# A change to a kernel

A Trainium2 kernel in Tile. Each change is traced through the code before it is run; then its result is given, and at the end why.

## The inputs

From the reference program:

~~~python
D_MODEL = 1024
BATCH = 1
SEQ = 1024
DEPTH = 1
DEC_BATCH = 8
DEC_SEQ = 4
PAST_LEN = 2048
PAGE_SIZE = 128
D_MIX = D_MODEL
D_CONV = D_MIX // 4
CONV_WIDTH = 31
H_HGRN = 4
DK_HGRN = 128
D_HGRN = D_MIX // 2
DV_HGRN = D_HGRN // H_HGRN
HGRN_CHUNK = 64
HEAD_DIM = 64
D_ATTN = D_MIX - D_CONV - D_HGRN
H_ATTN = D_ATTN // HEAD_DIM
KV_HEADS = 2
GROUP = H_ATTN // KV_HEADS
WINDOW = 128
ATTN_BLOCK = 128
NUM_BUCKETS = 32
MAX_DISTANCE = 128
D_FF = 4 * D_MODEL
N_MOD = 6
EPS = 1e-6
IN_SIZES = (D_CONV, D_CONV, H_HGRN * DK_HGRN, H_HGRN * DK_HGRN, D_HGRN, D_HGRN,
            D_ATTN, KV_HEADS * HEAD_DIM, KV_HEADS * HEAD_DIM)
IN_WIDTH = sum(IN_SIZES)
kernel_name = "hymba_conv_hgrn2_swa_adaln_step"
_drawn_inputs = setup_inputs
def setup_inputs(seed: int = 0) -> dict:
    key = jax.random.key(seed)
    ks = jax.random.split(key, 26)
    f32 = jnp.float32
    def nrm(k, shape, scale=1.0):
        return scale * jax.random.normal(k, shape, f32)
    w_buf = min(WINDOW, PAST_LEN)
    return {
        "x_prompt": nrm(ks[0], (BATCH, SEQ, D_MODEL)),
        "x_sample": nrm(ks[1], (DEC_BATCH, DEC_SEQ, D_MODEL)),
        "cache_conv": nrm(ks[2], (DEPTH, DEC_BATCH, CONV_WIDTH - 1, D_CONV), 0.5),
        "state_hgrn": nrm(ks[3], (DEPTH, DEC_BATCH, H_HGRN, DK_HGRN, DV_HGRN), 0.5),
        "cache_swa_k": nrm(ks[4], (DEPTH, DEC_BATCH, w_buf, KV_HEADS, HEAD_DIM)),
        "cache_swa_v": nrm(ks[5], (DEPTH, DEC_BATCH, w_buf, KV_HEADS, HEAD_DIM)),
        "c_prompt": nrm(ks[6], (BATCH, D_MODEL)),
        "c_sample": nrm(ks[7], (DEC_BATCH, D_MODEL)),
        "rel_bias": nrm(ks[8], (NUM_BUCKETS, H_ATTN), 0.5),
        "w_ada": nrm(ks[9], (DEPTH, D_MODEL, N_MOD * D_MODEL), 0.5 * D_MODEL ** -0.5),
        "b_ada": nrm(ks[10], (DEPTH, N_MOD * D_MODEL), 0.02),
        "norm_mix_g": 1 + nrm(ks[11], (DEPTH, D_MODEL), 0.05),
        "w_in": nrm(ks[12], (DEPTH, D_MODEL, IN_WIDTH), D_MODEL ** -0.5),
        "conv_w": nrm(ks[13], (DEPTH, CONV_WIDTH, D_CONV), CONV_WIDTH ** -0.5),
        "conv_b": nrm(ks[14], (DEPTH, D_CONV), 0.02),
        "conv_ln_g": 1 + nrm(ks[15], (DEPTH, D_CONV), 0.05),
        "conv_ln_b": nrm(ks[16], (DEPTH, D_CONV), 0.02),
        "hgrn_lb": nrm(ks[17], (DEPTH, H_HGRN * DK_HGRN), 0.5),
        "hgrn_norm_g": 1 + nrm(ks[18], (DEPTH, DV_HGRN), 0.05),
        "attn_sinks": nrm(ks[19], (DEPTH, H_ATTN), 0.5),
        "w_out": nrm(ks[20], (DEPTH, D_MIX, D_MODEL), D_MIX ** -0.5),
        "norm_mlp_g": 1 + nrm(ks[21], (DEPTH, D_MODEL), 0.05),
        "w_up": nrm(ks[22], (DEPTH, D_MODEL, D_FF), D_MODEL ** -0.5),
        "w_down": nrm(ks[23], (DEPTH, D_FF, D_MODEL), D_FF ** -0.5),
        "final_g": 1 + nrm(ks[24], (D_MODEL,), 0.05),
    }
def setup_inputs(seed=0):
    import zlib
    import numpy as np
    out = dict(_drawn_inputs(seed))
    spreads = {}
    factors = {'rel_bias': 16.349,
     'conv_b': 8.0,
     'conv_ln_g': 8.0,
     'conv_ln_b': 44.129,
     'hgrn_norm_g': 8.0,
     'attn_sinks': 64.0,
     'norm_mlp_g': 4.067}
    for name, (base, spread) in spreads.items():
        noise = np.random.default_rng([zlib.crc32(name.encode()), seed]).standard_normal(out[name].shape)
        drawn = base * np.exp(spread * noise) if base else spread * noise
        out[name] = __import__('jax').numpy.asarray(drawn.astype(out[name].dtype))
    for name, factor in factors.items():
        out[name] = (out[name] * factor).astype(out[name].dtype)
    return out
~~~

## The kernel

This version passes the check below. Parts that the changes do not touch are left out, as marked.

~~~python
from contextlib import ExitStack
import numpy as np
import concourse.bass as bass
import concourse.tile as tile
from concourse import mybir
from concourse.masks import make_identity
from concourse._compat import with_exitstack
F32 = mybir.dt.float32
F32R = mybir.dt.float32r
U8 = mybir.dt.uint8
AF = mybir.ActivationFunctionType
ALU = mybir.AluOpType
AX = mybir.AxisListType
PSUM = bass.MemoryType.PSUM
DRAM = bass.MemoryType.DRAM
P = 128
D = 1024
KD = D // P
NP = 1024
NB = 8
NI = 4
NS = NB * NI
T = NP + NS
CW = 352
NCH = T // CW
SP = NP - 2 * CW
FF = 4096
CONV = 31
EPS = 1e-6
NEG = -1e30
NC = 9
LW = 383
TZ = 32 * 384
# ... lines 34 to 39 left out
):
    nc = tc.nc
    pool = lambda st, **k: st.enter_context(tc.tile_pool(**k))
# ... lines 43 to 60 left out
    tt = nc.vector.tensor_tensor
    vcopy = nc.vector.tensor_copy
    scopy = nc.scalar.copy
    act = nc.scalar.activation
    def psum(src, tag, shape):
        n = int(np.prod(shape[1:]))
        v = src.tile([P, 512], F32, tag=tag, name="ps" + tag)[: shape[0], :n]
        return v.rearrange("p (a b) -> p a b", b=shape[2]) if len(shape) == 3 else v
# ... lines 69 to 71 left out
    def bc3(ap, n):
        return ap.unsqueeze(2).to_broadcast([ap.shape[0], ap.shape[1], n])
    def bcm(ap, n):
        return ap.unsqueeze(1).to_broadcast([ap.shape[0], n, ap.shape[1]])
    def v3(ap, b):
        return ap.rearrange("p (a b) -> p a b", b=b)
    def W(n=T, p=P):
        return wpool.tile([P, T], F32, tag="W", name="W")[:p, :n]
    def H(n=516, p=P):
        return hp.tile([P, 516], F32, tag="H", name="H")[:p, :n]
    def S(n, p=P, tag=None):
        return sm.tile([P, n], F32, tag=tag or f"s{n}", name="s")[:p]
# ... lines 84 to 86 left out
    ident = cp.tile([P, P], F32, name="ident")
    make_identity(nc, ident)
    ones = cp.tile([P, P], F32, name="ones")
    nc.vector.memset(ones, 1.0)
    id32 = cp.tile([P, 32], F32, name="id32")
    for j in range(4):
        nc.vector.tensor_copy(id32[j * 32 : j * 32 + 32, :], ident[j * 32 : j * 32 + 32, j * 32 : j * 32 + 32])
    mhalf = cp.tile([P, 16], F32, name="mhalf")
    nc.vector.memset(mhalf, -0.5)
    big_m = big.tile([P, KD, T], F32, name="big_m")
    hh = big.tile([P, KD, T], F32R, name="hh")
    hl = big.tile([P, KD, T], F32R, name="hl")
    mod = cp.tile([P, 48, 9], F32, name="mod")
    s1 = cp.tile([P, KD, 9], F32, name="s1")
    s2 = cp.tile([P, KD, 9], F32, name="s2")
    xsp = dp.tile([P, KD, T], F32, name="xsp")
    def rms_rstd(rstd, ss, inv):
        nc.gpsimd.tensor_scalar(out=rstd, in0=ss, scalar1=inv, scalar2=EPS, op0=ALU.mult, op1=ALU.add)
        nc.gpsimd.tensor_tensor(out=rstd, in0=rstd, in1=mhalf[: rstd.shape[0], : rstd.shape[1]], op=ALU.pow)
    def ring(parts, n):
        raw = rp.tile([P, D], F32, tag="wr", name="wr")
        v = v3(raw, n)
        for lo, hi, src in parts:
            load(v[:, :, lo:hi], src)
        wh = rp.tile([P, D], F32R, tag="wh", name="wh")
        wl = rp.tile([P, D], F32R, tag="wl", name="wl")
        scopy(wh, raw)
        tt(out=wl, in0=raw, in1=wh.bitcast(F32), op=ALU.subtract)
        return v3(wh, n), v3(wl, n)
    wcol = lambda w, n0, n1: w[0, :, n0:n1].rearrange("(k p) n -> p k n", p=P)
    def gemm(pt, wh, wl, order, rhs, c, first=True, last=True):
        for i, k in enumerate(order):
            a, b = rhs(k, c)
            mm(pt, lhsT=wh[:, k, :], rhs=a, start=(first and i == 0), stop=False)
            mm(pt, lhsT=wh[:, k, :], rhs=b, start=False, stop=False)
            mm(pt, lhsT=wl[:, k, :], rhs=a, start=False, stop=(last and i == len(order) - 1))
        return pt
    def hrhs(k, c):
        return hh[:, k, c * CW : (c + 1) * CW], hl[:, k, c * CW : (c + 1) * CW]
    vT = cp.tile([P, 89], F32, name="vT")
    bT = cp.tile([P, 48], F32, name="bT")
    cT = cp.tile([P, KD, 32], F32, name="cT")
    half = cp.tile([P, 5], F32, name="half")
    vec = lambda nm, i=0: vT[:, vo[nm] + i : vo[nm] + i + 1]
    nc.gpsimd.memset(cT, 0.0)
    pc = pso([P, KD, 9])
    for k in range(KD):
        tr(pc[:, k, :], cst[:, k * P : (k + 1) * P], ident[:9, :9])
    cth = v3(H(KD * 9), 9)
    act(cth, pc, AF.Tanh, scale=0.5)
    ts(out=cth, in0=cth, scalar1=0.5, scalar2=0.5, op0=ALU.mult, op1=ALU.add)
    tt(out=cT[:, :, 0:9], in0=cth, in1=pc, op=ALU.mult)
    fold = cp.tile([P, 9], F32, name="fold")
    brow = H(P, 48)
    vrow = H(P, 89)
    snk = cp.tile([P, 4], F32, name="snk")
    snr = cp.tile([P, 1], F32, name="snr")
    tabl = cp.tile([33, 4], F32, name="tabl")
    nc.vector.memset(tabl, 1.0)
    oneh = H(384, 33)
    masks = cp.tile([P, 5, 32], U8, name="masks")
    mraw = H(160)
    vo = {}
    def small_loads():
        load(fold, c_fold)
        load(brow, b_ada[0].rearrange("(a p) -> a p", p=P))
        yield
        r = 0
        for nm, src, n in (("nmix", norm_mix_g, 8), ("nmlp", norm_mlp_g, 8), ("cb", conv_b, 2), ("lg", conv_ln_g, 2),
                           ("lb", conv_ln_b, 2), ("hg", hgrn_norm_g, 1), ("hlb", hgrn_lb, 4)):
            load(vrow[r : r + n, :], src[0].rearrange("(a p) -> a p", p=P))
            vo[nm] = r
            r += n
            yield
        for ct in range(2):
            load(vrow[r : r + CONV, :], conv_w[0, :, ct * P : (ct + 1) * P])
            vo[f"cw{ct}"] = r
            r += CONV
            yield
        load(tabl[0:32, :], rel_bias)
        load(oneh, c_onehot)
        yield
        load(snk, sinks[0:1, :].to_broadcast([P, 4]))
        for h in range(4):
            load(snr[h * 32 : h * 32 + 32, :], sinks[0:1, h : h + 1].to_broadcast([32, 1]))
            yield
        load(mraw, c_mask.rearrange("p a b -> p (a b)"))
        yield
    hlg = lambda ct: half[:, ct : ct + 1]
    hlb = lambda ct: half[:, 2 + ct : 3 + ct]
    hhg = half[:, 4:5]
    def ada_units(b, early=False):
        st = {}
        def unit(q):
            if q == 0:
                st["p"] = (pso if early and b >= 4 else psa)([P, 512])
            pa, pm = st["p"][:, 0:256], v3(st["p"][:, 256:274], 9)
            if q < 2:
                raw = v3(W(D) if early else rp.tile([P, D], F32, tag="wr", name="wr"), 256)
                load(raw, w_ada[0, q * 512 : (q + 1) * 512, b * 256 : (b + 1) * 256].rearrange("(k p) n -> p k n", p=P))
                for k in range(4):
                    mm(pa[k * 32 : k * 32 + 32, :], lhsT=cT[:, q * 4 + k, :], rhs=raw[:, k, :], start=(q == 0), stop=(q == 1))
                if q == 1:
                    st["m"] = H(256)
                    scopy(st["m"], pa)
                    if not early:
                        unit(2)
            else:
                for i in range(2):
                    mm(pm[:, i, :], lhsT=st["m"][:, i * P : (i + 1) * P], rhs=fold, start=True, stop=True)
                tt(out=mod[:, b * 2 : b * 2 + 2, :], in0=pm, in1=bc3(bT[:, b * 2 : b * 2 + 2], 9), op=ALU.add)
        return [lambda q=q: unit(q) for q in range(3 if early else 2)]
    xts, dgs = {}, {}
    VT = lambda: vp.tile([P, NC, P], F32, tag="V", name="V", bufs=3)
    def x_load(t):
        n = P if t < 8 else NS
        xts[t] = VT().rearrange("p a b -> p (a b)")[:n, :D] if t < 3 else W(D, n)
        load(xts[t], x_prompt[0, t * P : (t + 1) * P, :] if t < 8 else x_sample.rearrange("b i d -> (b i) d"))
    def x_tile(t):
        n = P if t < 8 else NS
        xt = xts[t]
        ss, rs = S(1, n, "xss"), S(1, n, "xrs")
        act(hh[:n, t % 2 * 4 : t % 2 * 4 + 4, 2 * CW : 2 * CW + 256], v3(xt, 256), AF.Square, accum_out=ss)
        rms_rstd(rs, ss, 1.0 / D)
        dgs[t] = sm.tile([P, P], F32, tag="xdg", name="xdg", bufs=4)[:n, :n]
        nc.gpsimd.tensor_scalar(out=dgs[t], in0=ident[:n, :n], scalar1=rs, scalar2=None, op0=ALU.mult)
        for g in range(2):
            px = pso([P, 4, n])
            for k in range(4):
                kk = g * 4 + k
                tr(px[:, k, :], xt[:, kk * P : (kk + 1) * P], ident[:n, :n])
            vcopy(big_m[:, g * 4 : g * 4 + 4, t * P : t * P + n], px)
    def rstd_bc(c):
        pb = pso([P, CW])
        lo, hi = c * CW, (c + 1) * CW
        for t in range(NC):
            a, b = max(lo, t * P), min(hi, t * P + P)
            if a < b:
                dg = dgs[t]
                mm(pb[:, a - lo : b - lo], lhsT=ones[: dg.shape[0], :], rhs=dg[:, a - t * P : b - t * P], start=True, stop=True)
        return pb
    def mod_sample(sv, pb, s, sh, ks, eng=None):
        t2 = (eng or nc.vector).tensor_tensor
        t2(out=sv, in0=big_m[:, ks, NP:T], in1=bcm(pb[:, SP:CW], sv.shape[1]), op=ALU.mult)
        sv4 = sv.rearrange("p k (b i) -> p k b i", i=NI)
        b4 = lambda v: v[:, ks, 1:9].unsqueeze(3).to_broadcast([P, sv.shape[1], NB, NI])
        t2(out=sv4, in0=sv4, in1=b4(s), op=ALU.mult)
        t2(out=sv4, in0=sv4, in1=b4(sh), op=ALU.add)
        def split():
            scopy(hh[:, ks, NP:T], sv)
            t2(out=hl[:, ks, NP:T], in0=sv, in1=hh[:, ks, NP:T].bitcast(F32), op=ALU.subtract)
        return split
    def modulate(c, pb, s, sh, tmp, sv, k0=0, k1=KD, xh={}, eng=None):
        n = CW if c < NCH - 1 else SP
        a = slice(c * CW, c * CW + n)
        if c == NCH - 1:
            split = mod_sample(sv, pb, s, mod[:, sh : sh + KD, :], slice(k0, k1), eng)
        v0 = {}
        for k in range(k0, k1 + 1):
            if k < k1:
                v0[k] = tmp()
                if k in xh:
                    if k % 2:
                        ts(out=v0[k][:, :n], in0=xh[k][:, a], scalar1=s[:, k, 0:1], scalar2=mod[:, sh + k, 0:1], op0=ALU.mult, op1=ALU.add)
                    else:
                        act(v0[k][:, :n], xh[k][:, a], AF.Identity, scale=s[:, k, 0:1], bias=mod[:, sh + k, 0:1])
                    scopy(hh[:, k, a], v0[k][:, :n])
                else:
                    stt(out=v0[k][:, :n], in0=big_m[:, k, a], scalar=s[:, k, 0:1], in1=pb[:, :n], op0=ALU.mult, op1=ALU.mult)
                    act(hh[:, k, a], v0[k][:, :n], AF.Identity, bias=mod[:, sh + k, 0:1])
            if k > k0:
                v, hi, lo = v0[k - 1][:, :n], hh[:, k - 1, a].bitcast(F32), hl[:, k - 1, a]
                if k - 1 in xh:
                    tt(out=lo, in0=v, in1=hi, op=ALU.subtract)
                else:
                    stt(out=lo, in0=v, scalar=mod[:, sh + k - 1, 0:1], in1=hi, op0=ALU.add, op1=ALU.subtract)
        if c == NCH - 1:
            split()
    def s1_part(i):
        a = slice(2 * i, 2 * i + 2)
        stt(out=s1[:, a, :], in0=mod[:, 8 + 2 * i : 10 + 2 * i, :], scalar=1.0,
            in1=bc3(vT[:, vo["nmix"] + 2 * i : vo["nmix"] + 2 * i + 2], 9), op0=ALU.add, op1=ALU.mult)
    tz = dp.tile([1, 4 * TZ + P], F32, name="tz")
    bias = v3(W(D), 256)
    def make_bias():
        pz = pso([P, 384])
        trow = v3(H(P, 33), 32)
        vcopy(trow, bc3(tabl, 32))
        for h in range(4):
            mm(pz[h * 32 : h * 32 + 32, :], lhsT=trow[:, h, :], rhs=oneh, start=True, stop=True)
        zb = H(384)
        scopy(zb, pz)
        store(tz[0, 0 : 4 * TZ].rearrange("(p s) -> p s", s=384), zb)
        for a in range(4):
            o = 127 - 32 * a
            load(bias[a * 32 : a * 32 + 32], tz[0, o : o + 4 * TZ].rearrange("(h x) -> h x", x=TZ)[:, 0 : 32 * LW]
                 .rearrange("h (r s) -> r h s", s=LW)[:, :, 0:256])
    done = set()
    K8 = list(range(KD))
    def proj_units(parts, evac, key=None):
        st = {}
        def unit(c):
            if c == 0 and "w" not in st:
                pre()
            evac(c, gemm(psg([P, CW]), *st["w"], K8, hrhs, c))
            if c == NCH - 1 and key:
                done.add(key)
        def pre():
            st["w"] = ring([(lo, hi, wcol(w_in, n0, n0 + hi - lo)) for lo, hi, n0 in parts], P)
        def quarters(c):
            pt = (psg if c == 0 else pso)([P, CW])
            for p in range(4):
                gemm(pt, *st["w"], K8[2 * p : 2 * p + 2], hrhs, c, first=p == 0, last=p == 3)
                if p < 3:
                    yield
            evac(c, pt)
        return [lambda c=c: unit(c) for c in range(NCH)] + [pre, quarters]
    def lazy(f):
        box = []
        def get():
            if not box:
                box.append(f())
            return box[0]
        return get
    def copy_to(get):
        def f(c, ps):
            scopy(get()[:, c * CW : (c + 1) * CW], ps)
        return f
    qA, qB = big_m[:, 6, :], big_m[:, 7, :]
    kT = lazy(W)
    u_k = proj_units([(0, P, 2816)], copy_to(kT), "k")
    vaf = lazy(W)
    u_v = proj_units([(0, P, 2944)], copy_to(vaf), "va")
    u_qA = proj_units([(0, 64, 2560), (64, 128, 2688)], copy_to(lambda: qA), "qA")
    u_qB = proj_units([(0, 64, 2624), (64, 128, 2752)], copy_to(lambda: qB), "qB")
    conv_g = [lazy(W) for _ in range(2)]
    conv_a = [lambda: big_m[:, 4, :], lambda: big_m[:, 5, :]]
    conv_s = [vp.tile([P, NB, 34], F32, name=f"as{ct}") for ct in range(2)]
    def evac_gate(ct):
        def f(c, ps):
            v = conv_g[ct]()[:, c * CW : (c + 1) * CW]
            act(v, ps, AF.Tanh, scale=0.5)
            ts(out=v, in0=v, scalar1=0.5, scalar2=0.5, op0=ALU.mult, op1=ALU.add)
        return f
    def evac_val(ct):
        def f(c, ps):
            ap, sg, asm = conv_a[ct](), conv_g[ct](), conv_s[ct]
            n = CW if c < NCH - 1 else SP
            if c == 0:
                nc.gpsimd.memset(ap[:, 0:30], 0.0)
            tt(out=ap[:, 30 + c * CW : 30 + c * CW + n], in0=ps[:, :n], in1=sg[:, c * CW : c * CW + n], op=ALU.mult)
            if c == NCH - 1:
                tt(out=asm[:, :, 30:34], in0=v3(ps[:, SP:CW], NI), in1=v3(sg[:, NP:T], NI), op=ALU.mult)
        return f
    u_cg = [proj_units([(0, P, 256 + ct * P)], evac_gate(ct)) for ct in range(2)]
    u_cv = [proj_units([(0, P, ct * P)], evac_val(ct), f"conv{ct}") for ct in range(2)]
    qs = vp.tile([P, 4, NS], F32, name="qs")
    ks = vp.tile([P, 4, NS], F32, name="ks")
    fs = vp.tile([P, 4, NS], F32, name="fs")
    vsm = vp.tile([NS, 4, P], F32, name="vsm")
    Va = VT()
    hd = [dict(Q=lazy(W), K=lazy(W), f=lazy(W), vf=lazy(W)) for _ in range(4)]
    def evac_f(h):
        sc = lambda v: v[:, h : h + 1]
        def f_(c, ps):
            f, K = hd[h]["f"](), hd[h]["K"]()
            n = CW if c < NCH - 1 else SP
            a = slice(c * CW, c * CW + n)
            act(f[:, c * CW : (c + 1) * CW], ps, AF.Tanh, scale=0.5)
            ts(out=K[:, a], in0=f[:, a], scalar1=sc(lbN), scalar2=sc(lbC), op0=ALU.mult, op1=ALU.add)
            if c == NCH - 1:
                ts(out=ks[:, h, :], in0=f[:, NP:T], scalar1=sc(lbN), scalar2=sc(lbC), op0=ALU.mult, op1=ALU.add)
                ts(out=fs[:, h, :], in0=f[:, NP:T], scalar1=sc(lbB), scalar2=sc(lbA), op0=ALU.mult, op1=ALU.add)
            ts(out=f[:, a], in0=f[:, a], scalar1=sc(lbB), scalar2=sc(lbA), op0=ALU.mult, op1=ALU.add)
        return f_
    def evac_q(h):
        def f_(c, ps):
            n = CW if c < NCH - 1 else SP
            scopy(hd[h]["Q"]()[:, c * CW : c * CW + n], ps[:, :n])
            if c == NCH - 1:
                scopy(qs[:, h, :], ps[:, SP:CW])
        return f_
    def evac_g(h):
        def f_(c, ps):
            assert h == 3 or ("op", h) in done
            done.add(("gs", h))
            n = CW if c < NCH - 1 else SP
            parts = [("op", 0, n)] + ([("os", SP, CW)] if c == NCH - 1 else [])
            for key, lo, hi in parts:
                v = big_m[:, 2 + h, c * CW + lo : c * CW + hi]
                late = (key, h) in done
                t = H(CW)[:, : hi - lo] if late else v
# ... lines 379 to 387 left out
    def need(*keys):
        while not all(k in done for k in keys):
            yield
    def values(V, vf):
        for g in range(3):
            tg = range(g * 4, min(g * 4 + 4, NC))
            n = P if g < 2 else NS
            pvt = pso([n, len(tg), P])
            for i, t in enumerate(tg):
                tr(pvt[:, i, :], vf[:, t * P : t * P + n], ident)
            (vcopy if g == 1 else scopy)(V[:n, g * 4 : g * 4 + len(tg), :], pvt)
    def s_conv_prep():
        for g in range(2):
# ... lines 401 to 414 left out
    def s_conv_taps(ct):
        yield from need(f"conv{ct}")
        ap, asm = conv_a[ct](), conv_s[ct]
        pr = big_m[:, ct, 0:NP]
        sa = v3(big_m[:, ct, NP:T], NI)
        w = lambda j: vec(f"cw{ct}", j)
        ts(out=pr, in0=ap[:, 0:NP], scalar1=w(0), scalar2=vec("cb", ct), op0=ALU.mult, op1=ALU.add)
# ... lines 422 to 440 left out
    def s_conv_ln():
        yield from need("taps0", "taps1")
        for t in range(NC):
# ... lines 444 to 446 left out
            for ct in range(2):
                tr(pl[:, ct * P : (ct + 1) * P], big_m[:, ct, sl], ident)
            st, ag, rs = S(6, n, "bst"), S(2, n, "bag"), S(1, n, "brs")
            nc.vector.bn_stats(out=st, in_=pl)
# ... lines 451 to 462 left out
            act(th, z, AF.Tanh)
            stt(out=big_m[:, 0:2, sl], in0=th, scalar=1.0, in1=z, op0=ALU.add, op1=ALU.mult)
            yield
        done.add("mix_a")
    Vh = [lazy(VT) for _ in range(4)]
    def s_values():
        for h in range(4):
            yield from need(("i", h))
            values(Vh[h](), hd[h]["vf"]())
            scopy(vsm[:, h, :], Vh[h]()[:NS, 8, :])
            done.add(("vs", h))
            yield
    def s_hgrn(h):
# ... lines 476 to 478 left out
        A = big_m[:, 2 + h, :NP] if h < 3 else W(NP)
# ... lines 480 to 482 left out
        def level():
            pl = pso([P, 8, 32])
            for c in range(8):
                for j in range(4):
                    a = slice(c * P + j * 32, c * P + j * 32 + 32)
                    mm(pl[j * 32 : j * 32 + 32, c, :], lhsT=K[:, a], rhs=Q[:, a], start=True, stop=True)
            return pl
# ... lines 490 to 496 left out
        while m < P:
            n = NP // (2 * m)
            if m <= 16:
# ... lines 500 to 502 left out
                if m == 16:
                    evs += [lambda a=slice(j * 32, j * 32 + 32): vcopy(A3[a, :, a], Ab[a]) for j in range(4)]
            else:
                evs = []
                for g in range(2):
# ... lines 508 to 513 left out
                    for s in range(0, P, 2 * m):
                        evs.append(lambda s=s, g=g, pl=pl, m=m: scopy(A3[s : s + m, g * 4 : g * 4 + 4, s + m : s + 2 * m],
                                                                     pl[s : s + m, :, s + m : s + 2 * m]))
            pv = pm.rearrange("p (n two) -> p n two", two=2)
# ... lines 518 to 533 left out
        V = Vh[h]()
        S3 = v3(W(NP), P)
        KT = []
        for g in range(2):
            pk = pso([P, 4, P])
            for i in range(4):
                t0 = (g * 4 + i) * P
                tr(pk[:, i, :], K[:, t0 : t0 + P], ident)
            KT.append(v3(H(512), P))
            scopy(KT[g], pk)
        yield
        for g in range(2):
# ... lines 546 to 549 left out
            for i in range(4):
                c = g * 4 + i
                if c == 0:
                    vcopy(S3[:, 0, :], pkv[:, 0, :])
                else:
                    stt(out=S3[:, c, :], in0=S3[:, c - 1, :], scalar=pm[:, c : c + 1], in1=pkv[:, i, :], op0=ALU.mult, op1=ALU.add)
# ... lines 556 to 558 left out
        for g in range(2):
# ... lines 560 to 570 left out
            tt(out=ob, in0=po, in1=bc3(rs, P), op=ALU.mult)
            obs.append(ob)
            yield
        gfirst = ("gs", h) in done
        if gfirst:
            yield from need(("g", h))
        for g in range(2):
            pt = pso([P, 4 * P])
            for i in range(4):
                tr(pt[:, i * P : (i + 1) * P], obs[g][:, i, :], ident)
            v = big_m[:, 2 + h, g * 512 : (g + 1) * 512]
            if gfirst:
                stt(out=v, in0=pt, scalar=hhg, in1=v, op0=ALU.mult, op1=ALU.mult)
# ... lines 584 to 586 left out
    def s_hgrn_sample():
        yield from need(*[("vs", h) for h in range(4)])
        As = vp.tile([NS, 4, NS], F32, name="As")
        ps2 = vp.tile([P, 4, 16], F32, name="ps2")
        ps4 = vp.tile([P, 4, 8], F32, name="ps4")
        bdiag = vp.tile([NS, NB], F32, name="bdiag")
        load(bdiag, c_bdiag)
        def lev():
            pl = pso([NS, 4, NS])
            for h in range(4):
                mm(pl[:, h, :], lhsT=ks[:, h, :], rhs=qs[:, h, :], start=True, stop=True)
            return pl
# ... lines 599 to 612 left out
        osb = vp.tile([P, 4, NS], F32, name="osb")
# ... lines 614 to 619 left out
        for h in range(4):
# ... lines 621 to 623 left out
            for g in range(2):
                S0 = v3(H(512), P)
                load(S0, state_hgrn[0, g * 4 : g * 4 + 4, h].rearrange("b d v -> d b v"))
                S0s.append(S0)
                for i in range(4):
                    bs_ = slice((g * 4 + i) * NI, (g * 4 + i + 1) * NI)
                    mm(po[:, bs_], lhsT=S0[:, i, :], rhs=qs[:, h, bs_], start=False, stop=(g == 1 and i == 3))
            vcopy(osb[:, h, :], po)
            yield
            for g in range(2):
# ... lines 634 to 656 left out
        for h in range(4):
            v = big_m[:, 2 + h, NP:T]
            if ("g", h) in done:
                stt(out=v, in0=pf[:, h, :], scalar=hhg, in1=v, op0=ALU.mult, op1=ALU.mult)
# ... lines 661 to 663 left out
    def s_attn():
# ... lines 665 to 680 left out
        def score(c, kv):
# ... lines 682 to 686 left out
                   start=True, stop=True)
            sb = v3(H(), 258)
            nc.gpsimd.tensor_copy(sb[:, :, 256], snk[:, kv * 2 : kv * 2 + 2])
            stt(out=sb[:, :, s0:256], in0=psc[:, :, s0:256], scalar=0.125, in1=bias[:, kv * 2 : kv * 2 + 2, s0:256],
                op0=ALU.mult, op1=ALU.add)
            nm, den = S(2, P, "nm"), S(2, P, "den")
            nc.vector.tensor_reduce(out=nm, in_=sb[:, :, s0:257], axis=AX.X, op=ALU.max, negate=True)
            for pr in range(2):
                act(sb[:, pr, s0:257], sb[:, pr, s0:257], AF.Exp, bias=nm[:, pr : pr + 1], accum_out=den[:, pr : pr + 1])
            nc.vector.reciprocal(den, den)
            for pr in range(2):
                ts(out=sb[:, pr, s0:256], in0=sb[:, pr, s0:256], scalar1=den[:, pr : pr + 1], scalar2=None, op0=ALU.mult)
            return sb
        def trans(c, kv, sb):
            s0 = 0 if c else 128
            ppt = pso([P, 2, 256])
            for pr in range(2):
                for j in range(s0 // P, 2):
                    tr(ppt[:, pr, j * P : (j + 1) * P], sb[:, pr, j * P : (j + 1) * P], ident)
            pT = v3(H(512), 256)
            scopy(pT[:, :, s0:256], ppt[:, :, s0:256])
            return pT
        def pvm(c, kv, pT):
            j0 = 0 if c else 1
            pov = pso([P, P])
            for pr in range(2):
                for j in range(j0, 2):
                    mm(pov[pr * 64 : pr * 64 + 64, :], lhsT=Va[:, c - 1 + j, kv * 64 : kv * 64 + 64],
                       rhs=pT[:, pr, j * P : (j + 1) * P], start=(j == j0), stop=(j == 1))
            scopy(big_m[:, 6 + kv, c * P : (c + 1) * P], pov)
        us = [(c, kv) for c in range(8) for kv in range(2)]
        sbs, pts = {}, {}
        for i in range(len(us) + 2):
            if i >= 2:
                pvm(*us[i - 2], pts.pop(i - 2))
            if 1 <= i <= len(us):
                pts[i - 1] = trans(*us[i - 1], sbs.pop(i - 1))
            if i < len(us):
                sbs[i] = score(*us[i])
            yield
        done.add("attn")
    def s_attn_sample():
        yield from need("k", "va", "qA", "qB")
        kns = S(NS, P, "kns")
        vcopy(kns, kT()[:, NP:T])
        rep4 = vp.tile([4, 32], F32, name="rep4")
        load(rep4, c_rep)
        bmk = vp.tile([P, NB], F32, name="bmk")
        load(bmk, c_bmask)
        pbs = pso([P, 132])
        for h in range(4):
            mm(pbs[h * 32 : (h + 1) * 32, :], lhsT=rep4, rhs=bias[0:4, h, 0:132], start=True, stop=True)
        bs = vp.tile([P, 132], F32, name="bs")
        scopy(bs, pbs)
        qsm = vp.tile([P, 2, NS], F32, name="qsm")
        vcopy(qsm[:, 0, :], qA[:, NP:T])
        vcopy(qsm[:, 1, :], qB[:, NP:T])
        ssc = W()
        tt(out=v3(ssc[:, :NP], P), in0=bcm(bs[:, 0:128], NB), in1=bc3(bmk, P), op=ALU.add)
        tt(out=v3(ssc[:, NP:T], NI), in0=bcm(bs[:, 128:132], NB), in1=bc3(bmk, NI), op=ALU.add)
        for g in range(3):
            a = slice(g * 512, (g + 1) * 512) if g < 2 else slice(NP, T)
            if g < 2:
                kc = v3(H(512), P)
                load(kc, cache_k[0, g * 4 : g * 4 + 4].rearrange("b s k d -> s b (k d)"))
                pk = pso([P, 4 * P])
                for i in range(4):
                    tr(pk[:, i * P : (i + 1) * P], kc[:, i, :], ident)
                kg = H(512)
                scopy(kg, pk)
                yield
            else:
                kg = kns
            for kv in range(2):
                r = slice(kv * 64, kv * 64 + 64)
                pq = pso([P, a.stop - a.start])
                mm(pq[r, :], lhsT=qsm[r].rearrange("p a b -> p (a b)"), rhs=kg[r, :], start=True, stop=True)
                stt(out=ssc[r, a], in0=pq[r, :], scalar=0.125, in1=ssc[r, a], op0=ALU.mult, op1=ALU.add)
            yield
        nm, dn, ex, rc = (S(1, P, t) for t in ("snm", "sdn", "sex", "src"))
        nc.vector.reduce_max(out=nm, in_=ssc, axis=AX.X)
        ts(out=nm, in0=nm, scalar1=snr, scalar2=-1.0, op0=ALU.max, op1=ALU.mult)
        act(ssc, ssc, AF.Exp, bias=nm, accum_out=dn)
        act(ex, snr, AF.Exp, bias=nm)
        tt(out=dn, in0=dn, in1=ex, op=ALU.add)
        nc.vector.reciprocal(rc, dn)
        ts(out=ssc, in0=ssc, scalar1=rc, scalar2=None, op0=ALU.mult)
        yield
        osm = v3(vp.tile([P, 2 * NS], F32, name="osm"), NS)
        for g in range(3):
            n = 4 if g < 2 else 1
            if g < 2:
                vc = v3(H(512), P)
                load(vc, cache_v[0, g * 4 : g * 4 + 4].rearrange("b s k d -> s b (k d)"))
            pp = pso([P, n, P])
            w = P if g < 2 else NS
            for i in range(n):
                b = g * 4 + i
                tr(pp[:w, i, :], ssc[:, b * P : b * P + w], ident)
            pT = v3(H(n * P), P)
            scopy(pT[:w], pp[:w])
            yield
            pos = pso([P, 2, NS])
            for h in range(4):
                kv, pr = h // 2, h % 2
                d = slice(kv * 64, kv * 64 + 64)
                for i in range(n):
                    l = vc[:, i, d] if g < 2 else Va[:NS, 8, d]
                    mm(pos[pr * 64 : pr * 64 + 64, kv, :], lhsT=l, rhs=pT[:w, i, h * 32 : h * 32 + 32],
                       start=(i == 0), stop=(i == n - 1))
            if g == 0:
                vcopy(osm, pos)
            else:
                tt(out=osm, in0=osm, in1=pos, op=ALU.add)
            yield
        yield from need("attn")
        scopy(big_m[:, 6:8, NP:T], osm)
        done.add("attn_s")
    dense = []
    order = tc.manual_schedule(engines={mybir.EngineType.PE, mybir.EngineType.DVE, mybir.EngineType.Activation, mybir.EngineType.SP})
    with order:
        smalls = small_loads()
        rb = W()
        def rb_chunk(c):
            scopy(rb[:, c * CW : (c + 1) * CW], rstd_bc(c))
        next(smalls)
        for t in range(NC):
            x_load(t)
            next(smalls, None)
        for t in range(NC):
            x_tile(t)
            if t == 0:
                pv = pso([P, 48])
                tr(pv, brow, ident[:48, :48])
                scopy(bT, pv)
            if t in (3, 6):
                rb_chunk(t // 3 - 1)
        ada_e = []
        for p in range(4):
            a, b = ada_units(p, True), ada_units(p + 4, True)
            ada_e.append([a[0], a[1], b[0], a[2], b[1], b[2]])
        pv = pso([P, 89])
        tr(pv, vrow, ident[:89, :89])
        scopy(vT, pv)
        rb_chunk(2)
        xh = {k: VT().rearrange("p a b -> p (a b)")[:, :T] for k in range(3)}
        for c in range(NCH):
            for k in range(3):
                a = slice(c * CW, (c + 1) * CW)
                tt(out=xh[k][:, a], in0=big_m[:, k, a], in1=rb[:, a], op=ALU.mult)
        for i, u in enumerate(ada_e[0]):
            u()
            if i < 2:
                u_cg[i][NCH]()
        parts = [u[NCH + 1](c) for c in range(NCH) for u in u_cg]
        def mod_step(p, c):
            if c == 0:
                s1_part(p)
            modulate(c, rb[:, c * CW : (c + 1) * CW], s1, 0, lambda: H(CW),
                     v3(S(2 * NS), NS) if c == NCH - 1 else None, 2 * p, 2 * p + 2, xh, nc.gpsimd)
        mod_step(0, 0)
        mod_step(0, 1)
        for p in range(4):
            for c in range(NCH):
                for part in parts[2 * c : 2 * c + 2]:
                    next(part, None)
                if c == 1 and p < 3:
                    for u in ada_e[p + 1]:
                        u()
                if (p, c) < (3, 1):
                    mod_step(p + (c + 2) // 3, (c + 2) % 3)
            next(smalls, None)
        for _ in smalls:
            pass
        u_cv[0][NCH]()
        last_load = store(xsp[:, 4, :], big_m[:, 4, :])
    ctx.enter_context(tc.issue_after(last_load.ins))
    vcopy(masks, v3(mraw, 32))
    for k in (5, 0, 1, 6, 7, 2, 3):
        store(xsp[:, k, :], big_m[:, k, :])
    ts(out=half, in0=vT[:, vo["lg"] : vo["lg"] + 5], scalar1=0.5, scalar2=None, op0=ALU.mult)
    lb6 = cp.tile([P, 6, 4], F32, name="lb6")
    lbt, lbe, lbA, lbB, lbC, lbN = (lb6[:, i, :] for i in range(6))
    raw_lb = vT[:, vo["hlb"] : vo["hlb"] + 4]
    tt(out=lbt, in0=raw_lb, in1=raw_lb, op=ALU.subtract)
    act(lbe, lbt, AF.Exp)
    nc.vector.reciprocal(lbt, lbe)
    tt(out=lbe, in0=lbe, in1=lbt, op=ALU.mult)
    tt(out=lbt, in0=lbe, in1=lbe, op=ALU.subtract)
    ts(out=lbB, in0=lbt, scalar1=-0.5, scalar2=0.5, op0=ALU.mult, op1=ALU.add)
    tt(out=lbA, in0=lbt, in1=lbB, op=ALU.add)
    ts(out=lbC, in0=lbA, scalar1=-1.0, scalar2=1.0, op0=ALU.mult, op1=ALU.add)
    ts(out=lbN, in0=lbB, scalar1=-1.0, scalar2=None, op0=ALU.mult)
    for u in (u_cv[0], u_cv[1], u_k, u_v, u_qA, u_qB):
        dense += [(1.0, x) for x in u[:NCH]]
    for h in range(4):
        for u in (u_f[h], u_q[h], u_i[h]):
            dense += [(1.0, x) for x in u[:NCH]]
    for h in range(4):
        dense += [(1.0, x) for x in u_g[h][:NCH]]
    ada_l = [u for b in range(8, 24) for u in ada_units(b)]
    n_tail = 0
    n_early = len(ada_l) - n_tail
    slots = list(range(2, len(dense)))
    at = {}
    for i in range(n_early):
        at.setdefault(slots[int((i + 0.5) * len(slots) / n_early)], []).append(ada_l[i])
    plan = []
    for i, d in enumerate(dense):
        plan.append(d)
        plan += [(0.25, a) for a in at.get(i, [])]
    plan += [(0.25, a) for a in ada_l[n_early:]]
    def s_taps():
        yield from s_conv_taps(0)
        yield from s_conv_taps(1)
    streams = [[s_conv_prep(), 1.0, 0.0], [s_taps(), 1.25, 0.0], [s_attn(), 1.0, 0.0], [s_attn_sample(), 0.5, 0.0]]
    streams.append([s_values(), 1.0, 0.0])
    streams += [[s_hgrn(h), 1.0, 0.0] for h in range(4)]
    streams += [[s_conv_ln(), 1.0, 0.0], [s_hgrn_sample(), 1.0, 0.0]]
    def advance(w):
        for s in list(streams):
            s[2] += s[1] * w
            while s[2] >= 1.0:
                s[2] -= 1.0
                try:
                    next(s[0])
                except StopIteration:
                    streams.remove(s)
                    break
    for i, (w, fn) in enumerate(plan):
        fn()
        advance(w)
        if i == 10:
            make_bias()
    while streams:
        advance(1.0)
    KO = [6, 7, 0, 1, 2, 3, 4, 5]
    for c in range(NCH):
        a = slice(c * CW, (c + 1) * CW)
        for k in KO:
            scopy(hh[:, k, a], big_m[:, k, a])
            tt(out=hl[:, k, a], in0=big_m[:, k, a], in1=hh[:, k, a].bitcast(F32), op=ALU.subtract)
    for k in range(KD):
        load(big_m[:, k, :], xsp[:, k, :])
    p1.close()
    up = pool(ctx, name="up", bufs=6)
    us_ = pool(ctx, name="us", bufs=2)
    wp2 = ExitStack()
    np_ = pool(wp2, name="np_", bufs=2)
    nq_ = pool(wp2, name="nq_", bufs=1)
    stt(out=s2, in0=mod[:, 32:40, :], scalar=1.0, in1=bc3(vT[:, vo["nmlp"] : vo["nmlp"] + 8], 9), op0=ALU.add, op1=ALU.mult)
    def resid(n, c, ps, g0):
        w = CW if c < NCH - 1 else SP
        v = big_m[:, n, c * CW : c * CW + w]
        stt(out=v, in0=ps[:, :w], scalar=mod[:, g0 + n, 0:1], in1=v, op0=ALU.mult, op1=ALU.add)
        if c == NCH - 1:
            t4 = S(NS, P, "rs4")
            tt(out=v3(t4, NI), in0=v3(ps[:, SP:CW], NI), in1=bc3(mod[:, g0 + n, 1:9], NI), op=ALU.mult)
            v = big_m[:, n, NP:T]
            tt(out=v, in0=v, in1=t4, op=ALU.add)
    QB = CW // 4
    def norm2(acc, c):
        lo = c * CW
        pss = psg([QB, 4, 2])
        for i in range(4):
            mm(pss[:, i, :], lhsT=acc[:, i * QB : (i + 1) * QB], rhs=ones[:, 0:2], start=True, stop=True)
        ss, rs = S(4, QB, "nss"), S(4, QB, "nrs")
        vcopy(ss, pss[:, :, 0])
        rms_rstd(rs, ss, 1.0 / D)
        dg = v3(np_.tile([P, CW], F32, tag="nv", name="dg")[:QB], QB)
        tt(out=dg, in0=bcm(ident[:QB, :QB], 4), in1=bc3(rs, QB), op=ALU.mult)
        pb = psg([P, CW])
        mm(pb, lhsT=ones[:QB, :], rhs=dg.rearrange("p a b -> p (a b)"), start=True, stop=True)
        modulate(c, pb, s2, 24, lambda: np_.tile([P, CW], F32, tag="nv", name="nv"),
                 v3(nq_.tile([P, KD * NS], F32, tag="sv", name="sv"), NS) if c == NCH - 1 else None)
    acc = [nq_.tile([P, CW], F32, tag=f"acc{c}", name="acc") for c in range(NCH)]
    for n in range(KD):
        wh, wl = ring([(0, P, wcol(w_out, n * P, (n + 1) * P))], P)
        for c in range(NCH):
            resid(n, c, gemm(pso([P, CW]), wh, wl, KO, hrhs, c), 16)
            sl = slice(c * CW, (c + 1) * CW)
            if n == 0:
                act(acc[c], big_m[:, n, sl], AF.Square)
            else:
                tmp = np_.tile([P, CW], F32, tag="nsq", name="nsq")
                act(tmp, big_m[:, n, sl], AF.Square)
                tt(out=acc[c], in0=acc[c], in1=tmp, op=ALU.add)
            if n == KD - 1:
                norm2(acc[c], c)
    wp2.close()
    fp = pool(ctx, name="fp", bufs=1)
    fg = fp.tile([P, D], F32, name="fg")
    load(fg, final_g.rearrange("(o d) -> o d", o=1).to_broadcast([P, D]))
    G = 4
    NG = FF // P // G
    def up_unit(w, u, c):
        ps = gemm(pso([P, CW]), *w, K8, hrhs, c)
        sl = slice(c * CW, (c + 1) * CW)
        r = us_.tile([P, CW], F32, tag="ur", name="ur")
        v = us_.tile([P, CW], F32, tag="uv", name="uv")
        act(r, ps, AF.Relu)
        act(v, r, AF.Square)
        scopy(u[:, 0, sl], v)
        tt(out=u[:, 1, sl], in0=v, in1=u[:, 0, sl].bitcast(F32), op=ALU.subtract)
    def final_block(t):
# ... lines 992 to 995 left out
        for g in range(2):
            pt = pso([n, 512])
            for k in range(4):
                tr(pt[:, k * P : (k + 1) * P], big_m[:, g * 4 + k, sl], ident)
            jk = fp.tile([P, 512], F32, tag="fjk", name="fjk")
            act(jk[:n], pt, AF.Square, accum_out=ss[:, g : g + 1])
            pts.append(pt)
        nc.gpsimd.tensor_tensor(out=s_, in0=ss[:, 0:1], in1=ss[:, 1:2], op=ALU.add)
        rms_rstd(rs, s_, 1.0 / D)
        yo = fp.tile([P, D], F32, tag="yo", name="yo", bufs=2)
# ... lines 1006 to 1009 left out
    for g in range(NG):
        us, ws = [], []
        for i0 in range(0, G, 2):
            for i in (i0, i0 + 1):
                f = g * G + i
                ws.append(ring([(0, P, wcol(w_up, f * P, (f + 1) * P))], P))
                us.append(up.tile([P, 2, T], F32R, tag="u", name="u"))
            for c in range(NCH):
                for i in (i0, i0 + 1):
                    up_unit(ws[i], us[i], c)
        def urhs(k, c):
            sl = slice(c * CW, (c + 1) * CW)
            return us[k][:, 0, sl], us[k][:, 1, sl]
# ... lines 1023 to 1034 left out
def _bucket(n):
    n = np.maximum(n, 0)
    nf = np.maximum(n, 16).astype(np.float32)
    large = 16 + (np.log(nf / np.float32(16)) / np.float32(np.log(8.0)) * np.float32(16)).astype(np.int32)
    return np.where(n < 16, n, np.minimum(large, 31))
def _constants():
    s = np.arange(P)[:, None]
    s = s % 32
    t = np.arange(32)[None, :]
    mask = np.zeros((P, 5, 32), np.float32)
    for i in range(5):
        mask[:, i, :] = (((s >> i) ^ 1) == (t >> i)) & (((t >> i) & 1) == 1)
    onehot = np.zeros((33, 384), np.float32)
    for j in range(384):
# ... lines 1049 to 1051 left out
        else:
            onehot[32, j] = NEG
    fold = (np.arange(P)[:, None] % 32 == np.arange(9)[None]).astype(np.float32)
    rows = (np.arange(P) % 32) // 4
    bmask = np.where(rows[:, None] == np.arange(NB)[None], 0.0, NEG).astype(np.float32)
    bdiag = (np.arange(NS)[:, None] // NI == np.arange(NB)[None]).astype(np.float32)
    return dict(c_mask=mask, c_onehot=onehot, c_fold=fold, c_bmask=bmask, c_bdiag=bdiag,
                c_rep=np.tile(np.eye(4, dtype=np.float32), (1, 8)))
_INS = ["x_prompt", "x_sample", "cache_conv", "state_hgrn", "cache_swa_k", "cache_swa_v", "c_prompt", "c_sample",
# ... lines 1061 to 1063 left out
_OUTS = [(1, 1024, 1024), (8, 4, 1024), (1, 1, 30, 256), (1, 8, 30, 256), (1, 1, 4, 128, 128), (1, 8, 4, 128, 128),
         (1, 1, 128, 2, 64), (1, 8, 128, 2, 64), (1, 1, 128, 2, 64), (1, 8, 128, 2, 64)]
def kernel(**inputs):
# ... lines 1067 to 1071 left out
    for name in _INS:
        a = np.ascontiguousarray(every[name])
        arrays[f"in_{name}_dram"] = a
        args.append(nc.dram_tensor(f"in_{name}_dram", a.shape, mybir.dt.from_np(a.dtype), kind="ExternalInput").ap())
    for i, shape in enumerate(_OUTS):
        args.append(nc.dram_tensor(f"out_{i}_dram", shape, F32, kind="ExternalOutput").ap())
# ... lines 1078 to 1082 left out
~~~

## The check

Each version is built for the chip and then run in the instruction-level simulator with its race detector on. The run must end, and the outputs must be finite and agree with the reference within bounds. A version can fail by a data race, a semaphore race, a deadlock, NaN or inf, wrong values, a read of memory that it has not written, or a refusal by the build. The simulator fills memory that was never written with NaN and refuses most reads of bytes that still belong to an earlier tile. Tile gives a tile its slot at its first write; tiles of one tag take their slots in the order in which the code first writes them, while other ready work may be reordered; a deadlock over slots is found when the kernel is built.

## Change 1, to the kernel above

~~~diff
--- before.py
+++ after.py
@@ -215,7 +215,7 @@
             for k in range(4):
                 kk = g * 4 + k
                 tr(px[:, k, :], xt[:, kk * P : (kk + 1) * P], ident[:n, :n])
-            vcopy(big_m[:, g * 4 : g * 4 + 4, t * P : t * P + n], px)
+            (scopy if g == 0 and t % 2 else vcopy)(big_m[:, g * 4 : g * 4 + 4, t * P : t * P + n], px)
     def rstd_bc(c):
         pb = pso([P, CW])
         lo, hi = c * CW, (c + 1) * CW
@@ -809,10 +809,10 @@
         rb = W()
         def rb_chunk(c):
             scopy(rb[:, c * CW : (c + 1) * CW], rstd_bc(c))
-        next(smalls)
         for t in range(NC):
             x_load(t)
-            next(smalls, None)
+            next(smalls)
+        next(smalls)
         for t in range(NC):
             x_tile(t)
             if t == 0:
@@ -824,7 +824,7 @@
         ada_e = []
         for p in range(4):
             a, b = ada_units(p, True), ada_units(p + 4, True)
-            ada_e.append([a[0], a[1], b[0], a[2], b[1], b[2]])
+            ada_e.append([a[0], a[1], b[0], b[1], a[2], b[2]])
         pv = pso([P, 89])
         tr(pv, vrow, ident[:89, :89])
         scopy(vT, pv)
@@ -836,8 +836,8 @@
                 tt(out=xh[k][:, a], in0=big_m[:, k, a], in1=rb[:, a], op=ALU.mult)
         for i, u in enumerate(ada_e[0]):
             u()
-            if i < 2:
-                u_cg[i][NCH]()
+            if i in (2, 3):
+                u_cg[i - 2][NCH]()
         parts = [u[NCH + 1](c) for c in range(NCH) for u in u_cg]
         def mod_step(p, c):
             if c == 0:
@@ -850,8 +850,8 @@
             for c in range(NCH):
                 for part in parts[2 * c : 2 * c + 2]:
                     next(part, None)
-                if c == 1 and p < 3:
-                    for u in ada_e[p + 1]:
+                if c < 2 and p < 3:
+                    for u in ada_e[p + 1][4 * c : 4 * c + 4]:
                         u()
                 if (p, c) < (3, 1):
                     mod_step(p + (c + 2) // 3, (c + 2) % 3)
~~~

### Trace

1. The hunks, in order:
   - `x_tile`: the evacuation of `px` for `g == 0` and odd `t` moves from VectorE to ScalarE. It touches a `pso` bank and `big_m[:, 0:4, ...]`.
   - Loads: `next(smalls)` now follows each `x_load(t)`, with one more after the loop. It touches the SP order and tag H (`brow`, `vrow`).
   - `ada_e`: `b[1]` moves ahead of `a[2]`. It touches the two `st["p"]` banks, the two `st["m"]` H tiles and the W raws.
   - The two `u_cg` preloads move from units 0 and 1 to units 2 and 3 (tags wr, wh, wl).
   - `ada_e[p + 1]` is split: `[0:4]` at `c == 0` and `[4:8]` at `c == 1`.

2. Is the moved copy legal and complete? `scopy` is `nc.scalar.copy`, and ScalarE may read PSUM and write SBUF. Both sides are F32, with shape `[128, 4, n]`. Odd `t` gives 1, 3, 5, 7, so `n` is 128; t=8 stays on VectorE. Group 0 writes rows 0:4 and group 1 rows 4:8, which are disjoint. The two `px` tiles are separate `pso` allocations, and the Trainium skill's page on PSUM says different banks run clean when two engines read them together. Tile tracks the tile dependencies, so the later readers (the `xh` products and the `stt` over `big_m`) wait for the new writer.

3. Could the new ACT instruction close a cycle on the ordered engines? For t=1 the ACT order is Square over `xt`, then the `px` copy. The copy needs four transposes, which need `xt` and `ident`, but no later ACT result. `rb_chunk(0)` comes after t=3 and reads `dgs` 0 to 2, produced earlier. Every edge points backwards in the written order.

4. Does the generator cover its loads, and can the bare `next(smalls)` run out? Yields: 1 after `fold`/`brow`, 7 for the vectors, 2 for `conv_w`, 1 for `tabl`/`oneh`, 4 for `snr`, 1 for `mraw`; 16 in all. The old code advanced 1 + 9 = 10 times; the new one advances 9 + 1 = 10 times. At t=0 it issues `fold` and `brow`, at t=1 `nmix`, at t=8 the first `conv_w`, and the extra call the second. Thus `brow` is loaded before the transpose at t=0 of the second loop, and all 89 rows (8+8+2+2+2+1+4 = 27, plus 62) before `tr(pv, vrow, ...)`. H first writes stay in the order `brow`, `vrow`. StopIteration is not reachable.

5. Unit order for p=0 is a0, a1, b0, [cg0 weights], b1, [cg1 weights], a2, b2. `a` takes its bank from `psa` and `b` (b ≥ 4) from `pso`. Can a `start` clear a partial sum? In a's bank q=0 writes four quadrants with `start=True`, q=1 adds with `start=False`, and ScalarE copies `pa` to `st["m"]`. Only then does a2 write columns 256:274 with `start=True`. b1 works in another bank. By the PSUM page the clear is confined to the bank and quadrants written, so it does not reach b's sums. a2 overwrites its own bank's bits after `pa` has been evacuated, and nothing further accumulates there.

6. Are the convolution weights there when used? `pre` sets `st["w"]` at i=2 for ct 0 and i=3 for ct 1. The `quarters` generators are created afterwards and first advanced in the p loop. Early ada raws come from W, not wr, so the rings keep their mutual order, and each raw is read by the matmuls written right after it.

7. Split slices: each list has 6 units. `[0:4]` gives a0, a1, b0, b1; `[4:8]` gives a2, b2. All six run once for p = 0, 1, 2. Is `mod` ready? At (p,0) the call is `mod_step(p, 2)`, which reads group p, finished earlier. At (p,1), a2 and b2 write `mod` columns 2(p+1) and 2(p+5) = 10+2p, two each; then `mod_step(p + 1, 0)` calls `s1_part(p+1)`, which reads 8+2(p+1) = 10+2p. That matches. At (2,1) the columns are 6:8 and 14:16, exactly what group 3 needs. At (2,2) and (3,0) only group 3 is read.

8. Does the longer hold of b's bank exhaust `pso`? The parts at index 2 to 5 hold `pso` banks until p=3.
   - p=0: b0 takes 1, the c=1 parts add 2 (3 live), b2 frees 1, and the c=2 parts add 2 (4 live).
   - p=1: b0 at c=0 makes 5, and b2 at c=1 returns to 4.
   - p=2: again 5, then 4.
   - p=3: no ada bank.
   
   The old order also reached 5, at (1,1) and (2,1). `mod_step` receives `rb`, an SBUF tile, and opens no PSUM tile. `psa` holds one tile, freed by a2 before the next a0; `psg` holds the two c=0 parts as before. Peak banks do not grow.

9. H does grow. Between b1 and a2 both `st["m"]` tiles are live, now across `mod_step(p, 2)`, where `v0[k]` and `v0[k-1]` overlap. `oneh` is first written at the end of p=0 and lives until `make_bias`. The peak is 2 + 2 + 1 = 5; the former peak was about 3. `mraw` is loaded at the earliest after p=3 and does not coincide. If `hp` had fewer than 5 slots, a write of `mod_step` could wait for a2's read later in the order. The `hp` count lies in left-out lines. Later printed code holds more: attention keeps `pT` and `sb` across a yield, sample attention keeps `vc` and `pT`, and each `s_hgrn` keeps two `KT` and later two `obs`, while the streams advance together. That supports at least 5, without proving it.

10. W: are more tiles live? Each raw is written and consumed inside its unit, so one raw at a time in the written order, beside `rb` and, late, the `conv_g` tiles. The latter are first written at p=3, after the last ada unit. No increase. The W tile written by SP waits only on work earlier in the written order.

11. Do PE and ACT stay acyclic over the split? a2's matmul at (p,1) waits for the ACT copy of `pa` at (p,0), which waits for a1's matmuls, all earlier. `mod_step(p, 2)` on ACT and DVE needs `hh`, `rb` and old `mod` columns. The gpsimd `mod_sample` depends on the same and is not held to a manual place. No wait points forward.

12. Weighing: data, flags, counts and PSUM peaks all close. The riskiest new access is the pair of `st["m"]` tiles held across `mod_step(p, 2)`; their read in a2/b2 still precedes `mod_step(p + 1, 0)`, and the later streams' simultaneous H use indicates enough slots. The remaining risk is a slot deadlock at build from the unseen `hp` size. The forecast is a pass.

Verdict before the run: it passes the check (chance of passing: 88 in 100).

### Result

The version passed the check.

## Why change 1 passed

A near version produced NaN or inf:

~~~text
NonfiniteError: pso_364 has 3968 nan elements, 34.831460674157306%
~~~

From that version to this one:

~~~diff
--- before.py
+++ after.py
@@ -812,5 +812,6 @@
         for t in range(NC):
             x_load(t)
-            next(smalls, None)
+            next(smalls)
+        next(smalls)
         for t in range(NC):
             x_tile(t)
~~~

The easiest place to break is the supply of rows to `tr(pv, vrow, ident[:89, :89])`. `small_loads` fills `vrow` over several yields: call 1 loads `fold` and `brow`, calls 2 to 8 the seven vectors (27 rows), call 9 `conv_w` for ct 0 (rows 27 to 57), and call 10 ct 1 (rows 58 to 88). The old code made 1 + 9 calls. This version makes 9 in the loop plus the extra `next(smalls)` after it, again 10, so all 89 rows have a writer before the transpose.

The near version kept the calls in the loop and had no call after it: 9 calls. The load into rows 58 to 88 came only with a `next(smalls, None)` at the end of a p trip, after the transpose in program order. The transpose turns 31 unwritten rows into 31 columns over 128 partitions: 31 × 128 = 3968 NaN of 128 × 89 = 11392, which is 34.83 percent, the count and share in the message. `pso_364` is thus very likely the `pv` of 89 columns. The rule, from the check's description, is that memory never written holds NaN.

The other moves keep their order: `a[2]` and `b[2]` for group p + 1 still precede `mod_step(p + 1, 0)`, and each `u_cg` preload precedes its `quarters`.

The trace in hindsight. Step 4 decided it: it counted ten calls and placed the second `conv_w` load on the extra call, the very line the near version lacks. Step 9 rested on left-out lines: the size of `hp` is not printed, and its five live H tiles were supported only by later use; the pass settles that no slot deadlock arises. Step 8 likewise compared PSUM peaks without the pool sizes, and the pass settles that too. The simulator run found no race in the ScalarE copy of step 2; the chip itself is not run.

To carry over. When a change moves or drops calls that advance a generator of loads, count the calls before the first reader and match them, yield by yield, to the rows that reader takes.
